# Scatter of the expert output rows to DRAM in the mixture-of-experts phase

A Trainium2 kernel in raw Bass, reviewed for correctness before it was run.

## The reference

~~~python
import jax, jax.numpy as jnp
from jax import lax
import numpy as np
D_MODEL = 1024
BATCH = 1
SEQ = 1024
DEPTH = 1
EPS = 1e-6
RWKV_HEADS = 8
RWKV_HEAD_DIM = 64
D_RWKV = RWKV_HEADS * RWKV_HEAD_DIM
DECAY_LORA = 64
AAA_LORA = 64
GATE_LORA = 128
LN_X_EPS = 64e-5
MLA_HEADS = 8
QK_NOPE_DIM = 64
QK_ROPE_DIM = 32
QK_HEAD_DIM = QK_NOPE_DIM + QK_ROPE_DIM
V_HEAD_DIM = 64
D_MLA = MLA_HEADS * V_HEAD_DIM
Q_LORA = 256
KV_LORA = 128
ROPE_THETA = 10000.0
Q_BLOCK = 128
RWKV_COLS = 3 * D_RWKV + DECAY_LORA + AAA_LORA + GATE_LORA
MLA_COLS = Q_LORA + KV_LORA + QK_ROPE_DIM
N_BRANCHES = 2
D_IN = RWKV_COLS + MLA_COLS + N_BRANCHES * D_MODEL
D_BRANCH = 512
N_GROUPS = 4
EXPERTS_PER_GROUP = 8
N_EXPERTS = N_GROUPS * EXPERTS_PER_GROUP
TOP_K = 2
D_EXPERT = 256
kernel_name = "hybrid_rwkv7_mla_hmoe_adaln_block"
def rmsnorm(x, g):
    xf = x.astype(jnp.float32)
    y = xf * lax.rsqrt(jnp.mean(xf * xf, axis=-1, keepdims=True) + EPS)
    return (y * g.astype(jnp.float32)).astype(x.dtype)
def modulate(h, shift, scale):
    return h * (1 + scale[:, None, :]) + shift[:, None, :]
def token_shift(z):
    return jnp.pad(z, ((0, 0), (1, 0), (0, 0)))[:, :-1]
def rope(x, cos, sin):
    x1, x2 = jnp.split(x, 2, axis=-1)
    return jnp.concatenate([x1 * cos - x2 * sin, x2 * cos + x1 * sin], axis=-1)
def rwkv7_scan(r, w, k, v, kk, b):
    bsz, _, nh, n = r.shape
    xs = tuple(jnp.moveaxis(t.astype(jnp.float32), 1, 0) for t in (r, w, k, v, kk, b))
    def step(state, inp):
        r_t, w_t, k_t, v_t, kk_t, b_t = inp
        sa = jnp.einsum('bhij,bhj->bhi', state, -kk_t)
        state = (state * w_t[:, :, None, :]
                 + sa[..., None] * b_t[:, :, None, :]
                 + v_t[..., None] * k_t[:, :, None, :])
        y = jnp.einsum('bhij,bhj->bhi', state, r_t)
        return state, y
    state0 = jnp.zeros((bsz, nh, n, n), jnp.float32)
    _, ys = lax.scan(step, state0, xs)
    return jnp.moveaxis(ys, 0, 1)
def rwkv7_branch(z, mu, w0, w_decay_up, a0, w_a_up, w_g_up, k_k, k_a, r_k, ln_w, ln_b):
    bsz, s, _ = z.shape
    z = z + (token_shift(z) - z) * mu
    zr, zk, zv, zw, za, zg = jnp.split(
        z, [D_RWKV, 2 * D_RWKV, 3 * D_RWKV, 3 * D_RWKV + DECAY_LORA,
            3 * D_RWKV + DECAY_LORA + AAA_LORA], axis=-1)
    w_log = -jax.nn.softplus(-(w0 + jnp.tanh(zw) @ w_decay_up)) - 0.5
    decay = jnp.exp(-jnp.exp(w_log.astype(jnp.float32)))
    a = jax.nn.sigmoid(a0 + za @ w_a_up)
    g = jax.nn.sigmoid(zg) @ w_g_up
    heads = lambda t: t.reshape(bsz, s, RWKV_HEADS, RWKV_HEAD_DIM)
    kk = heads(zk * k_k).astype(jnp.float32)
    kk = kk / jnp.maximum(jnp.sqrt(jnp.sum(kk * kk, axis=-1, keepdims=True)), 1e-12)
    k = zk * (1 + (a - 1) * k_a)
    r_h, k_h, v_h, a_h = heads(zr), heads(k), heads(zv), heads(a)
    y = rwkv7_scan(r_h, heads(decay), k_h, v_h, kk, kk * a_h)
    mean = jnp.mean(y, axis=-1, keepdims=True)
    var = jnp.mean(jnp.square(y - mean), axis=-1, keepdims=True)
    y = ((y - mean) * lax.rsqrt(var + LN_X_EPS)).reshape(bsz, s, D_RWKV)
    y = (y * ln_w.astype(jnp.float32) + ln_b.astype(jnp.float32)).astype(z.dtype)
    bonus = jnp.sum(r_h * k_h * r_k, axis=-1, keepdims=True) * v_h
    return (y + bonus.reshape(bsz, s, D_RWKV)) * g
def causal_attention(q, k, v):
    bsz, s, nh, dv = v.shape
    q = q.transpose(0, 2, 1, 3)
    k = k.transpose(0, 2, 1, 3)
    v = v.transpose(0, 2, 1, 3)
    scale = QK_HEAD_DIM ** -0.5
    kpos = jnp.arange(s)
    def block(i):
        start = i * Q_BLOCK
        qb = lax.dynamic_slice_in_dim(q, start, Q_BLOCK, axis=2)
        sc = jnp.einsum('bhqd,bhkd->bhqk', qb, k).astype(jnp.float32) * scale
        qpos = start + jnp.arange(Q_BLOCK)
        sc = jnp.where(kpos[None, :] <= qpos[:, None], sc, -jnp.inf)
        p = jax.nn.softmax(sc, axis=-1).astype(v.dtype)
        return jnp.einsum('bhqk,bhkd->bhqd', p, v)
    o = lax.map(block, jnp.arange(s // Q_BLOCK))
    return o.transpose(1, 0, 3, 2, 4).reshape(bsz, s, nh, dv)
def mla_branch(z, cos, sin, g_q_a, w_uq, g_kv_a, w_ukv, q_norm, k_norm):
    bsz, s, _ = z.shape
    zq, zkv, zpe = jnp.split(z, [Q_LORA, Q_LORA + KV_LORA], axis=-1)
    q = (rmsnorm(zq, g_q_a) @ w_uq).reshape(bsz, s, MLA_HEADS, QK_HEAD_DIM)
    kv = (rmsnorm(zkv, g_kv_a) @ w_ukv).reshape(bsz, s, MLA_HEADS, QK_NOPE_DIM + V_HEAD_DIM)
    k_nope, v = jnp.split(kv, [QK_NOPE_DIM], axis=-1)
    k_pe = jnp.broadcast_to(zpe[:, :, None, :], (bsz, s, MLA_HEADS, QK_ROPE_DIM))
    k = jnp.concatenate([k_nope, k_pe], axis=-1)
    q = rmsnorm(q, q_norm)
    k = rmsnorm(k, k_norm)
    q = jnp.concatenate([q[..., :QK_NOPE_DIM], rope(q[..., QK_NOPE_DIM:], cos, sin)], axis=-1)
    k = jnp.concatenate([k[..., :QK_NOPE_DIM], rope(k[..., QK_NOPE_DIM:], cos, sin)], axis=-1)
    o = causal_attention(q, k, v)
    return o.reshape(bsz, s, D_MLA)
def hier_moe(h, w_rg, b_rg, w_re, b_re, w_e_gate, w_e_up, w_e_down):
    bsz, s, d = h.shape
    t = h.reshape(-1, d)
    g_logits = (t @ w_rg).astype(jnp.float32) + b_rg.astype(jnp.float32)
    p_group = jax.nn.softmax(g_logits, axis=-1)
    g_idx = jnp.argmax(g_logits, axis=-1)
    p_g = jnp.take_along_axis(p_group, g_idx[:, None], axis=-1)
    e_logits = ((t @ w_re).astype(jnp.float32) + b_re.astype(jnp.float32)).reshape(
        -1, N_GROUPS, EXPERTS_PER_GROUP)
    e_in_group = jnp.take_along_axis(e_logits, g_idx[:, None, None], axis=1)[:, 0]
    p_e = jax.nn.softmax(e_in_group, axis=-1)
    top_w, top_i = lax.top_k(p_e, TOP_K)
    top_w = top_w / jnp.sum(top_w, axis=-1, keepdims=True) * p_g
    expert_id = g_idx[:, None] * EXPERTS_PER_GROUP + top_i
    combine = jnp.sum(jax.nn.one_hot(expert_id, N_EXPERTS, dtype=jnp.float32)
                      * top_w[..., None], axis=1).astype(t.dtype)
    out = jnp.zeros_like(t)
    for e in range(N_EXPERTS):
        hid = jax.nn.silu(t @ w_e_gate[e]) * (t @ w_e_up[e])
        out = out + combine[:, e:e + 1] * (hid @ w_e_down[e])
    return out.reshape(bsz, s, d)
def setup_inputs(seed: int = 0) -> dict:
    key = jax.random.key(seed)
    ks = iter(jax.random.split(key, 40))
    L = DEPTH
    nrm = lambda shape, scale: jax.random.normal(next(ks), shape, jnp.float32) * scale
    gain = lambda shape: 1.0 + nrm(shape, 0.02)
    x = nrm((BATCH, SEQ, D_MODEL), 1.0)
    c = nrm((BATCH, D_MODEL), 1.0)
    offset = jax.random.randint(next(ks), (BATCH, 1), 0, 4096, dtype=jnp.int32)
    positions = (offset + jnp.arange(SEQ, dtype=jnp.int32)[None, :]).astype(jnp.int32)
    return {
        'x': x,
        'c': c,
        'positions': positions,
        'w_ada': nrm((L, D_MODEL, 6 * D_MODEL), D_MODEL ** -0.5),
        'b_ada': nrm((L, 6 * D_MODEL), 0.01),
        'g_norm_mix': gain((L, D_MODEL)),
        'w_in': nrm((L, D_MODEL, D_IN), D_MODEL ** -0.5),
        'mu_shift': jax.random.uniform(next(ks), (L, RWKV_COLS), jnp.float32),
        'w0': -2.0 + nrm((L, D_RWKV), 0.5),
        'w_decay_up': nrm((L, DECAY_LORA, D_RWKV), 0.5 * DECAY_LORA ** -0.5),
        'a0': nrm((L, D_RWKV), 0.1),
        'w_a_up': nrm((L, AAA_LORA, D_RWKV), AAA_LORA ** -0.5),
        'w_g_up': nrm((L, GATE_LORA, D_RWKV), GATE_LORA ** -0.5),
        'k_k': 0.85 + nrm((L, D_RWKV), 0.05),
        'k_a': 1.0 + nrm((L, D_RWKV), 0.05),
        'r_k': nrm((L, RWKV_HEADS, RWKV_HEAD_DIM), 0.1),
        'ln_x_w': gain((L, D_RWKV)),
        'ln_x_b': nrm((L, D_RWKV), 0.01),
        'g_q_a': gain((L, Q_LORA)),
        'w_uq': nrm((L, Q_LORA, MLA_HEADS * QK_HEAD_DIM), Q_LORA ** -0.5),
        'g_kv_a': gain((L, KV_LORA)),
        'w_ukv': nrm((L, KV_LORA, MLA_HEADS * (QK_NOPE_DIM + V_HEAD_DIM)), KV_LORA ** -0.5),
        'q_norm': gain((L, QK_HEAD_DIM)),
        'k_norm': gain((L, QK_HEAD_DIM)),
        'w_branch': nrm((L, N_BRANCHES, D_BRANCH, D_MODEL), D_BRANCH ** -0.5),
        'w_out': nrm((L, D_MODEL, D_MODEL), D_MODEL ** -0.5),
        'g_norm_ffn': gain((L, D_MODEL)),
        'w_router_group': nrm((L, D_MODEL, N_GROUPS), D_MODEL ** -0.5),
        'b_router_group': nrm((L, N_GROUPS), 0.01),
        'w_router_expert': nrm((L, D_MODEL, N_EXPERTS), D_MODEL ** -0.5),
        'b_router_expert': nrm((L, N_EXPERTS), 0.01),
        'w_e_gate': nrm((L, N_EXPERTS, D_MODEL, D_EXPERT), D_MODEL ** -0.5),
        'w_e_up': nrm((L, N_EXPERTS, D_MODEL, D_EXPERT), D_MODEL ** -0.5),
        'w_e_down': nrm((L, N_EXPERTS, D_EXPERT, D_MODEL), D_EXPERT ** -0.5),
    }
def reference(x, c, positions, w_ada, b_ada, g_norm_mix, w_in, mu_shift, w0, w_decay_up,
              a0, w_a_up, w_g_up, k_k, k_a, r_k, ln_x_w, ln_x_b, g_q_a, w_uq, g_kv_a,
              w_ukv, q_norm, k_norm, w_branch, w_out, g_norm_ffn, w_router_group,
              b_router_group, w_router_expert, b_router_expert, w_e_gate, w_e_up, w_e_down):
    freqs = ROPE_THETA ** (-(jnp.arange(0, QK_ROPE_DIM, 2, dtype=jnp.float32) / QK_ROPE_DIM))
    ang = positions.astype(jnp.float32)[..., None] * freqs
    cos = jnp.cos(ang)[:, :, None, :].astype(x.dtype)
    sin = jnp.sin(ang)[:, :, None, :].astype(x.dtype)
    for l in range(DEPTH):
        mod = jax.nn.silu(c) @ w_ada[l] + b_ada[l]
        sh_m, sc_m, gt_m, sh_f, sc_f, gt_f = jnp.split(mod, 6, axis=-1)
        h = modulate(rmsnorm(x, g_norm_mix[l]), sh_m, sc_m)
        z = h @ w_in[l]
        z_rwkv, z_mla, z_gates = jnp.split(z, [RWKV_COLS, RWKV_COLS + MLA_COLS], axis=-1)
        y_rwkv = rwkv7_branch(z_rwkv, mu_shift[l], w0[l], w_decay_up[l], a0[l], w_a_up[l],
                              w_g_up[l], k_k[l], k_a[l], r_k[l], ln_x_w[l], ln_x_b[l])
        y_mla = mla_branch(z_mla, cos, sin, g_q_a[l], w_uq[l], g_kv_a[l], w_ukv[l],
                           q_norm[l], k_norm[l])
        gate_rwkv, gate_mla = jnp.split(jax.nn.sigmoid(z_gates), N_BRANCHES, axis=-1)
        merged = gate_rwkv * (y_rwkv @ w_branch[l, 0]) + gate_mla * (y_mla @ w_branch[l, 1])
        x = x + gt_m[:, None, :] * (merged @ w_out[l])
        h2 = modulate(rmsnorm(x, g_norm_ffn[l]), sh_f, sc_f)
        x = x + gt_f[:, None, :] * hier_moe(h2, w_router_group[l], b_router_group[l],
                                            w_router_expert[l], b_router_expert[l],
                                            w_e_gate[l], w_e_up[l], w_e_down[l])
    return x
_drawn_inputs = setup_inputs
def setup_inputs(seed=0):
    import zlib
    import numpy as np
    out = dict(_drawn_inputs(seed))
    spreads = {}
    factors = {'g_norm_mix': 2.694,
     'ln_x_w': 26.588,
     'ln_x_b': 53.543,
     'g_q_a': 8.0,
     'g_kv_a': 4.365,
     'q_norm': 7.934,
     'k_norm': 8.0,
     'b_router_group': 64.0,
     'b_router_expert': 25.446,
     'k_k': 6.107,
     'g_norm_ffn': 3.892}
    for name, (base, spread) in spreads.items():
        noise = np.random.default_rng([zlib.crc32(name.encode()), seed]).standard_normal(out[name].shape)
        drawn = base * np.exp(spread * noise) if base else spread * noise
        out[name] = __import__('jax').numpy.asarray(drawn.astype(out[name].dtype))
    for name, factor in factors.items():
        out[name] = (out[name] * factor).astype(out[name].dtype)
    return out
~~~

## The kernel before

This version passed the check below.

Parts that the change does not touch are left out, as marked.

~~~python
import math
from contextlib import ExitStack, contextmanager
import numpy as np
import concourse.bass as bass
from concourse import mybir
P = 128
D = 1024
SEQ = 1024
KD = D // P
NT = SEQ // P
EPS = 1e-6
HEADS = 8
N = 64
D_RWKV = HEADS * N
CT = D_RWKV // P
RWKV_COLS = 3 * D_RWKV + 64 + 64 + 128
RT = RWKV_COLS // P
LN_EPS = 64e-5
Q_LORA, KV_LORA, ROPE = 256, 128, 32
MLA_COLS = Q_LORA + KV_LORA + ROPE
QKD = 96
GATE0 = RWKV_COLS + MLA_COLS
NE, NG, EPG, FE = 32, 4, 8, 256
B = 2
NW = 3
PIECE = 2
LANE = 32
ROOM = 3 * LANE
FIXED = NE * ROOM // P
UNIT = 64
NOVER = 32
NPASS = FIXED + NOVER // B
SURE = FIXED
WB = 5
AHEAD = 4
XSLOTS = 3
YSLOTS = 4
ROUND = 1.5 * 2.0 ** 23
CHUNK = 64
LEVELS = [2, 4, 8, 16, 32]
DECAY = -math.exp(-0.5)
# ... lines 42 to 45 left out
ALU = mybir.AluOpType
ACT = mybir.ActivationFunctionType
AX = mybir.AxisListType
CONST = {}
# ... lines 50 to 54 left out
NCONST = _at
# ... lines 56 to 73 left out
RCOL = {}
# ... lines 75 to 79 left out
NRCOL = _at
# ... lines 81 to 88 left out
NORM_SUM, NORM_BACK = CT * 32, CT * P
# ... lines 90 to 96 left out
PCOL = {}
# ... lines 98 to 101 left out
NPCOL = _at
# ... lines 103 to 139 left out
def build(nc, x, c, w_ada, b_ada, g_norm_mix, g_norm_ffn, w_decay_up, w_a_up, w_g_up, g_q_a, w_uq, g_kv_a,
          w_ukv, w_out, w_e_gate, w_e_up, w_e_down, pcol, w_rwkv, w_mla, w_gates, w_br, pos, w_router, b_router,
          qk_gain, consts, route, norm_sel, out):
    h_dram = nc.dram_tensor("h_spill", (P, KD * SEQ), f32, kind="Internal").ap()
    mod_dram = nc.dram_tensor("mod_rows", (1, 6 * D), f32, kind="Internal").ap()
    qk_dram = nc.dram_tensor("qk_cols", (QKD, 2 * HEADS * SEQ), f32, kind="Internal").ap()
    v_dram = nc.dram_tensor("value_rows", (P, NT * D_RWKV), f32, kind="Internal").ap()
    yr_dram = nc.dram_tensor("rwkv_rows", (P, CT * SEQ), f32, kind="Internal").ap()
    h2_dram = nc.dram_tensor("h2_rows", (SEQ, D), f32, kind="Internal").ap()
    y_dram = nc.dram_tensor("expert_rows", (2 * SEQ, D), f32, kind="Internal").ap()
    ctx = ExitStack()
    with ctx:
        def sb(st, name, shape, dt=f32):
            return st.enter_context(nc.sbuf_tensor(name, shape, dt))
        here, before = [], []
        held = [ctx.enter_context(ExitStack()) for _ in range(2)]
        gu_in = [ctx.enter_context(nc.semaphore(f"gu_in{i}")) for i in range(WB)]
        dn_in = [ctx.enter_context(nc.semaphore(f"dn_in{i}")) for i in range(WB)]
        xg_in = [ctx.enter_context(nc.semaphore(f"xg_in{i}")) for i in range(XSLOTS)]
        r_in = [ctx.enter_context(nc.semaphore(f"r_in{i}")) for i in range(2 * NT)]
        w_in7 = [ctx.enter_context(nc.semaphore(f"w_in7{i}")) for i in range(2)]
        h_in7 = [ctx.enter_context(nc.semaphore(f"h_in7{i}")) for i in range(KD // PIECE)]
        mod_out = ctx.enter_context(nc.semaphore("mod_out"))
        y_out4 = ctx.enter_context(nc.semaphore("y_out4"))
        pair_in = [ctx.enter_context(nc.semaphore(f"pair_in{i}")) for i in range(HEADS // 2)]
        qk_out = ctx.enter_context(nc.semaphore("qk_out"))
        v_out = [ctx.enter_context(nc.semaphore(f"v_out{i}")) for i in range(2)]
# ... lines 167 to 169 left out
        def sem(st, name):
            here.append(held[0].enter_context(nc.semaphore(name)))
# ... lines 172 to 187 left out
        CH = 2 * D // 512
        R0, K0, V0, WA, GL = 0, CT, 2 * CT, 3 * CT, 3 * CT + 1
        ps = ctx.enter_context(nc.psum_tensor("ps", [P, 8, 512], f32))
# ... lines 191 to 194 left out
        YTM = sb(ctx, "YTM", [P, CT, SEQ])
# ... lines 196 to 213 left out
        QK = 2 * HEADS
# ... lines 215 to 227 left out
        SH_M, SC_M = mod[:, 0:D], mod[:, D:2 * D]
        w_ada_v = w_ada[0].rearrange("(p k) n -> p k n", k=KD)
        QUARTERS = [slice(32 * j, 32 * j + 32) for j in range(CH)]
# ... lines 231 to 269 left out
        def three(out, wt, mov, k, kn):
            nc.tensor.matmul(out, wt[0], mov[0], start=(k == 0), stop=False)
            nc.tensor.matmul(out, wt[0], mov[1], start=False, stop=False)
            return nc.tensor.matmul(out, wt[1], mov[0], start=False, stop=(k == kn - 1))
        with phase() as st:
            wbuf0 = alias("wbuf0", [P, KD, CH, 512], f32)
# ... lines 276 to 321 left out
            HALVES = range(2 * RT)
# ... lines 323 to 793 left out
        with phase() as st:
# ... lines 795 to 797 left out
            rn = sb(st, "rn", [P, 256])
            buf = sb(st, "kbuf", [P, 2, SEQ])
            one_ka = sb(st, "one_ka", [P, CT])
            to_heads = sel[:, 0:NORM_SUM].rearrange("p (c m) -> p c m", c=CT)
# ... lines 802 to 808 left out
            with nc.Block() as block:
# ... lines 810 to 824 left out
                def _(act):
# ... lines 826 to 831 left out
                    for c_ in range(CT):
# ... lines 833 to 838 left out
                        if c_ >= 2:
                            act.wait_ge(k_s, c_ - 1)
                        nc.scalar.activation(buf[:, c_ % 2], aa[:, c_], ACT.Identity, scale=PC("k_a", c_),
                                             bias=one_ka[:, c_:c_ + 1]).then_inc(buf_s, 1)
                    nc.scalar.activation(Z(GL), Z(GL), ACT.Sigmoid)
                @block.vector
                def _(dve):
# ... lines 846 to 850 left out
                    for c_ in range(CT):
# ... lines 852 to 857 left out
                        dve.wait_ge(kk_s, c_ + 1)
                        nc.vector.tensor_tensor(Z(K0 + c_), Z(K0 + c_), buf[:, c_ % 2], ALU.mult).then_inc(k_s, 1)
                        nc.vector.tensor_tensor(aa[:, c_], aa[:, c_], kk[:, c_], ALU.mult)
                    rows2.add_bias(dve, CH)
# ... lines 862 to 908 left out
        with phase() as st:
# ... lines 910 to 924 left out
            S = sb(st, "S", [P, 2, CT, N])
# ... lines 926 to 942 left out
            PER = dict(cum=4, pre=2, ex=3, rk=1, mul=4, ce=2, dg=2, trv=1, bon=1, trn=1, trc=2, tokv=1, bon_ev=1,
# ... lines 944 to 950 left out
            NL = len(LEVELS)
            BATCHES = (slice(0, 5), slice(5, 6), slice(6, 7), slice(7, 8))
            TURN = tuple(IB_ for IB_ in ((6, 7), (6, 7), (6, 7), (0, 1), (6, 7), (0, 1), (6, 7), (0, 1)))
            USED = (None, 0, 1, None, 2, 3, 4, 5)
# ... lines 955 to 965 left out
            IB, AB, YB, EB = (0, 1), (2, 3), (4, 5), (6, 7)
            CHROWS = (slice(0, CHUNK), slice(CHUNK, P))
# ... lines 968 to 971 left out
            PERIODS = range(-1, NT + 1)
# ... lines 973 to 976 left out
            with nc.Block() as block:
# ... lines 978 to 1348 left out
                def _(pe):
# ... lines 1350 to 1468 left out
                    def inner_outputs(q, part):
                        if part == 0 and q:
                            wait("y_ev", q - 1, 1)
                        for h in range(HEADS):
                            c_ = h // 2
                            at = slice(c_ * N, (c_ + 1) * N)
                            for rows in CHROWS:
                                if part == 0:
                                    nc.tensor.matmul(ps[rows, YB[h % 2], at], mats[rows, q % 2, h, 1], wu[rows, h, 1],
                                                     start=(c_ == 0), stop=False, skip_group_check=True)
                                else:
                                    m = nc.tensor.matmul(ps[rows, YB[h % 2], at], mats[rows, q % 2, h, 3],
                                                         tok_rows(q, 2, h)[rows], start=False, stop=False,
                                                         skip_group_check=True)
                        if part:
                            m.then_inc(sm["yi"], 1)
                    def state_inputs(q, part):
                        if part == 0:
                            wait("mp_ev", q, 2)
                        for c_ in range(CT):
                            at = slice(c_ * N, (c_ + 1) * N)
                            for ch, rows in enumerate(CHROWS):
                                for h in (2 * c_, 2 * c_ + 1):
                                    half = head(h)[1]
                                    if part == 0:
                                        nc.tensor.matmul(ps[half, AB[ch], at], tok_rows(q, 0, h)[rows], wu[rows, h, 1],
                                                         start=(c_ == 0), stop=False, skip_group_check=True)
                                    else:
                                        m = nc.tensor.matmul(ps[half, AB[ch], at], tok_rows(q, 1, h)[rows],
                                                             tok_rows(q, 2, h)[rows], start=False, stop=False,
                                                             skip_group_check=True)
                        if part:
                            m.then_inc(sm["si"], 1)
                    def state(q, ch):
# ... lines 1503 to 1506 left out
                        for h in range(HEADS):
                            c_, half = head(h)
                            m = nc.tensor.matmul(ps[half, AB[ch], c_ * N:(c_ + 1) * N], mt[half, ch, c_], S[half, ch, c_],
                                                 start=False, stop=(c_ == CT - 1), skip_group_check=True)
                        m.then_inc(sm["st"], 1)
                    def state_outputs(q, ch):
# ... lines 1513 to 1515 left out
                        for h in range(HEADS):
                            c_, half = head(h)
                            m = nc.tensor.matmul(ps[rows, YB[h % 2], c_ * N:(c_ + 1) * N], pt[half, c_, rows],
                                                 S[half, ch, c_], start=False, stop=(c_ == CT - 1), skip_group_check=True)
                        if ch:
                            m.then_inc(sm["y"], 1)
# ... lines 1522 to 1621 left out
        KLATE = 3
        SPLITS = [None, None] + list(range(KLATE, KD))
        SPLIT_AT = 24
# ... lines 1625 to 1628 left out
        with ExitStack():
            with phase() as st:
# ... lines 1631 to 1654 left out
                NU = len(units)
# ... lines 1656 to 1669 left out
                with nc.Block() as block:
# ... lines 1671 to 1680 left out
                    def _(pe):
                        def scores(u):
# ... lines 1683 to 1686 left out
                            for h, i, o in units[u]:
# ... lines 1688 to 1695 left out
                                diag = ps[:, 2 * (u % 2) + end // 512, end % 512:end % 512 + P]
                                nc.tensor.matmul(diag, q, kT_[:, i * P:(i + 1) * P], start=True, stop=False)
                                nc.tensor.matmul(diag, identr[:], causalr[:], start=False, stop=True).then_inc(s_mm, 1)
                        def turn(u):
                            pe.wait_ge(e_s, first[u + 1])
# ... lines 1701 to 1837 left out
        with phase() as st:
            s7 = ExitStack()
            M = alias("M", [P, 2, KD, SEQ])
            G = sb(s7, "G", [P, 2, KD, SEQ])
# ... lines 1842 to 1867 left out
            N_GATES = 2 * KD
# ... lines 1869 to 1903 left out
            def _(pe):
# ... lines 1905 to 1919 left out
                with pe.Fori(1, KD) as i:
                    for br in range(2):
                        gate_tile(i, br, False)
                def branch_tile(i, b, first):
                    pe.wait_ge(w_lo, 2 * i + (b - 1 + N_GATES))
# ... lines 1925 to 1940 left out
                with pe.Fori(1, KD // 2) as i:
                    for b in range(2):
                        branch_tile(i, b, False)
                pe.wait_ge(mer, 2 * KD - 2)
                def row_transposes(u):
# ... lines 1946 to 2049 left out
                    for br in range(2):
                        weights(br, 2 * i + (br + 1))
                weights(0, N_GATES - 1)
                dve.wait_ge(v_hi, 1)
                low_part(v_lo7[:], YTM[:], vh).then_inc(v_lo, 1)
                weights(1, N_GATES)
                def merge(i, b):
                    m = 2 * i + b
                    g = [G[:, br, bass.ds(m, 1)].rearrange("p a n -> p (a n)") for br in range(2)]
                    for br in range(2):
                        dve.wait_ge(g_ev, N_GATES)
                        dve.wait_ge(b_mm, 2 * m + (br + 1))
                        nc.vector.tensor_tensor(g[br], g[br], flat(ps[:, 4 * b + 2 * br:4 * b + 2 * br + 2]),
                                                ALU.mult).then_inc(mer, 1)
                    dve.wait_ge(mer, 2 * m + 2)
                    nc.vector.tensor_tensor(g[0], g[0], g[1], ALU.add).then_inc(m_add, 1)
                def merged(m):
                    dve.wait_ge(m_hi, m + 1)
                    g = [g_[:, bass.ds(m, 1)].rearrange("p a n -> p (a n)") for g_ in (ml, G[:, 0], mh)]
                    low_part(*g).then_inc(m_lo, 1)
                def out_weights(k):
                    dve.wait_ge(wo_hi, k + 1)
                    low_part(wo_l[:, k], hraw[:, 1, k], wo_h(k)).then_inc(wo_lo, 1)
                with dve.Fori(0, KD // 2 - 1) as i:
                    for b in range(2):
                        merge(i, b)
                        weights(b, 2 * i + (b + N_GATES + 1))
                        merged(2 * i + b)
                for b in range(2):
                    merge(KD // 2 - 1, b)
                    out_weights(2 * b)
                    out_weights(2 * b + 1)
                    merged(KD - 2 + b)
                for k in range(CT, KD):
                    out_weights(k)
                dve.wait_ge(gt_in, 16)
                dve.wait_ge(x_in7, 16)
                dve.wait_ge(mods, 64)
                def logits(u):
                    dve.wait_ge(lmm, u + 1)
                    nc.vector.tensor_tensor(lg[:, u], ps[:, 6, 0:NG + NE], br_[:], ALU.add).then_inc(lg_s, 1)
                for t in range(NT):
                    dve.wait_ge(o_mm, t + 1)
                    if t >= 2:
                        dve.wait_ge(ssq, t - 1)
                    tmp = wraw[:, t % 2]
                    nc.vector.tensor_tensor(tmp, flat(ps[:, 2 * (t % 2):2 * (t % 2) + 2]),
                                            gt, ALU.mult).then_inc(o_ev, 1)
                    dve.wait_ge(o_ev, t + 1)
                    nc.vector.tensor_tensor(x1[:, t], x1[:, t], tmp, ALU.add).then_inc(o_add, 1)
                    col = ss[:, t:t + 1]
                    dve.wait_ge(ssq, t + 1)
                    nc.vector.tensor_scalar(col, col, 1.0 / D, EPS, ALU.mult, ALU.add).then_inc(msq, 1)
                    dve.wait_ge(root, t + 1)
                    nc.vector.reciprocal(col, col).then_inc(inv, 1)
                    if t >= 3:
                        dve.wait_ge(h2_out[t % 3], 16 * (t // 3))
                        dve.wait_ge(tr, 2 * (t - 2))
                    dve.wait_ge(inv, t + 1)
                    nc.vector.scalar_tensor_tensor(h2[:, t % 3], x1[:, t], col, scf[:], ALU.mult, ALU.mult)\
                      .then_inc(h2_mid, 1)
                    dve.wait_ge(h2_mid, t + 1)
                    nc.vector.tensor_tensor(h2[:, t % 3], h2[:, t % 3], shf, ALU.add).then_inc(h2_s, 1)
                    if t:
                        logits(t - 1)
                logits(NT - 1)
            s7.close()
            table = sb(st, "table", [1, NOVER + 1], i32)
            rt = sb(st, "rt", [P, NRCOL])
            g1 = sb(st, "g1", [P, NT, NG])
            gsum = sb(st, "gsum", [P, NT])
            blk = sb(st, "blk", [P, NE])
            inc = sb(st, "inc", [P, NE])
            m1 = sb(st, "m1", [P, 4, NT])
            rowp = sb(st, "rowp", [P, 2, NT])
            tbf = sb(st, "tbf", [1, NOVER + 1])
            idx = sb(st, "idx", [P, NPASS + 2], i32)
            home = sb(st, "home", [P, NPASS + 2], i32)
            homef = sb(st, "homef", [P, 2, NPASS + 2])
            now = sb(st, "now", [P, 2], i32)
            dn = sb(st, "dn", [P, WB, 2, D])
            rows = alias("rows", [P, 2 * NT, D], f32)
            gu = sb(st, "gu", [P, WB, 2, KD, FE])
            xg = sb(st, "xg", [P, XSLOTS, D])
            row_is = alias("row_is", [P, 2, NT, P], f32)
            each = alias("each", [P, 8, NT, NE], f32)
            xT = sb(st, "xT", [P, 2, KD, P])
            block_is = alias("block_is", [P, 2, NT, NPASS + 2], f32)
            sg = sb(st, "sg", [P, 2, FE])
            hid = sb(st, "hid", [P, 2, FE])
            cmp_ = alias("cmp", [1, NOVER * NE], f32)
            hidT = sb(st, "hidT", [P, 2, 2, P])
            gt = sb(st, "gt9", [P, D])
            e1, e2, both, beyond, rank = (each[:, i] for i in range(5))
            hot = each[:, 5:7]
            sel, upto = (each[:, i].rearrange("p t e -> p (t e)") for i in (2, 7))
            yo = YTM
            dch, ge, gx, mm8, tb_s, one_s, idx_mm, idx_s, rt_in, cleared = sems(
                st, "dch8", "ge", "gx", "mm8", "tb_s", "one_s", "idx_mm", "idx_s", "rt_in", "cleared")
            gt_in, xt_s, xt_ev, gmm, sg_s, hid_mid, hid_s, ht, ht_ev, dmm, y_ev, turned, all_out, acc, o_out, home_s, listed, chosen, stored, \
                over_gu, over_dn = sems(
                st, "gt_in9", "xt_s", "xt_ev", "gmm", "sg_s9", "hid_mid", "hid_s", "ht", "ht_ev", "dmm", "y_ev9",
                "turned", "all_out", "acc", "o_out", "home_s", "listed", "chosen", "stored", "over_gu", "over_dn")
            y_out = slots(st, "y_out9", YSLOTS)
            wg_v = w_e_gate[0].rearrange("e (p k) n -> p e k n", k=KD)
            wu_v = w_e_up[0].rearrange("e (p k) n -> p e k n", k=KD)
            wd_v = w_e_down[0].rearrange("e (p k) n -> p e k n", k=2)
            GB = (2, 3)
            IDX = 5
            def R(name):
                a, b = RCOL[name]
                return rt[:, a:b]
            def expert(m, c_):
                return 4 * (m // 3) + (4 * (m % 3) + c_) // 3
            def last_pass(e):
                return 3 * (e // 4) + (0, 1, 2, 2)[e % 4]
            OVER_W = tuple((NE + b) % WB for b in range(B))
            OVER_FREE = max(last_pass(NE + b - WB) for b in range(B))
            def steps(eng):
                eng.wait_ge(tb_s, 1)
                return eng.value_load(table[0:1, NOVER:NOVER + 1], min_val=1, max_val=NOVER // B)
            def arrived(eng, sem_, experts, unit):
                for e in sorted(set(experts)):
                    eng.wait_ge(sem_[e % WB], unit * (e // WB + 1))
            @block.sync
            def _(sp):
                def load_gate_up(e):
                    for half, view in enumerate((wg_v, wu_v)):
                        sp.dma_start(gu[:, e % WB, half], view[:, e]).then_inc(gu_in[e % WB], 16)
                def load_down(e):
                    sp.dma_start(dn[:, e % WB], wd_v[:, e]).then_inc(dn_in[e % WB], 16)
                sp.wait_ge(o_mm, NT)
                sp.dma_start(rt[:], route).then_inc(rt_in, 16)
                load_gate_up(0)
                load_down(0)
                sp.wait_ge(h2_s, NT)
                sp.dma_start(h2_v[NT - 1], h2[:, (NT - 1) % 3]).then_inc(h2_out[(NT - 1) % 3], 16)
                for e in range(1, WB):
                    load_gate_up(e)
                    load_down(e)
                sp.wait_ge(idx_s, 1)
                sp.dma_start(gt[:], mod_dram[:, 5 * D:6 * D].broadcast_to([P, D])).then_inc(gt_in, 16)
                for e in range(WB, NE):
                    sp.wait_ge(gmm, last_pass(e - WB) + 1)
                    load_gate_up(e)
                    sp.wait_ge(dmm, 2 * last_pass(e - WB) + 2)
                    load_down(e)
                n = steps(sp)
                with sp.Fori(0, n) as i:
                    for b in range(B):
                        e = sp.value_load(table[0:1, bass.ds(B * i + b, 1)], min_val=0, max_val=NE - 1)
                        w = OVER_W[b]
                        sp.wait_ge(over_gu, i + 1)
                        for half, view in enumerate((wg_v, wu_v)):
                            sp.dma_start(gu[:, w, half], view[:, bass.ds(e, 1)].rearrange("p a k n -> p (a k) n"))\
                              .then_inc(gu_in[w], 16)
                        sp.wait_ge(over_dn, i + 1)
                        sp.dma_start(dn[:, w], wd_v[:, bass.ds(e, 1)].rearrange("p a k n -> p (a k) n"))\
                          .then_inc(dn_in[w], 16)
            @block.gpsimd
            def _(pool):
                def fetch(col, buf):
                    pool.indirect_dma_start(
                        out=xg[:, buf], out_offset=None, in_=h2_dram,
                        in_offset=bass.IndirectOffsetOnAxis(ap=col.bitcast(u32), axis=0),
                        bounds_check=SEQ - 1, oob_is_err=False).then_inc(xg_in[buf], 16)
                def send(col, buf):
                    pool.indirect_dma_start(
                        out=y_dram, out_offset=bass.IndirectOffsetOnAxis(ap=col.bitcast(u32), axis=0),
                        in_=yo[:, buf], in_offset=None,
                        bounds_check=2 * SEQ - 1, oob_is_err=False).then_inc(y_out[buf], 16)
                clear_signals_of_last_phase(pool)
                pool.wait_ge(h2_s, NT)
                nc.gpsimd.memset(xg[:], 0.0).then_inc(cleared, 1)
                pool.wait_ge(cleared, 1)
                for b in range(3):
                    pool.wait_ge(h2_out[b], 16 * len(range(b, NT, 3)))
                pool.wait_ge(idx_s, 1)
                for m in range(FIXED + 1):
                    if m >= XSLOTS:
                        pool.wait_ge(xt_s, 2 * (m - XSLOTS) + 2)
                    fetch(idx[:, m:m + 1], m % XSLOTS)
                    if m == XSLOTS:
                        pool.wait_ge(home_s, 1)
                    if m >= XSLOTS + 2:
                        j = m - XSLOTS - 2
                        pool.wait_ge(y_ev, 2 * j + 2)
                        send(home[:, j:j + 1], j % YSLOTS)
                for j in range(FIXED - XSLOTS - 1, FIXED):
                    pool.wait_ge(y_ev, 2 * j + 2)
                    send(home[:, j:j + 1], j % YSLOTS)
                n = steps(pool)
                with pool.Fori(0, n) as i:
                    pool.wait_ge(xt_s, 2 * i + (2 * FIXED + 2))
                    nc.gpsimd.tensor_copy(now[:, 0:1], idx[:, bass.ds(i + (FIXED + 1), 1)]).then_inc(listed, 1)
                    pool.wait_ge(listed, 2 * i + 1)
                    pool.sem_inc(chosen, 1)
                    fetch(now[:, 0:1], 0)
                    pool.wait_ge(y_out[0], i * 16 + 16 * (FIXED // YSLOTS))
                    pool.sem_inc(chosen, 1)
                    nc.gpsimd.tensor_copy(now[:, 1:2], home[:, bass.ds(i + FIXED, 1)]).then_inc(listed, 1)
                    pool.wait_ge(listed, 2 * i + 2)
                    pool.sem_inc(chosen, 1)
                    pool.wait_ge(y_ev, 2 * i + (2 * FIXED + 2))
                    pool.sem_inc(chosen, 1)
                    send(now[:, 1:2], 0)
                    pool.sem_inc(chosen, 1)
            @block.tensor
            def _(pe):
                pe.wait_ge(ge, 3)
                nc.tensor.matmul(ps[:, 6, 0:NT * NE], R("behind"), sel, start=True, stop=False)
                pe.wait_ge(ge, 4)
                nc.tensor.matmul(ps[:, 7, 0:NE], C("ones"), upto.rearrange("p (e t) -> p e t", t=NT)[:, :, NT - 1],
                                 start=True, stop=True)
                nc.tensor.matmul(ps[:, 6, 0:NT * NE], C("ones"), upto, start=False, stop=True).then_inc(mm8, 1)
                for i in range(2):
                    pe.wait_ge(one_s, i + 1)
                    for t in range(NT):
                        m = nc.tensor.matmul(ps[:, IDX, 0:NPASS + 2], row_is[:, i, t], block_is[:, i, t],
                                             start=(i == 0 and t == 0), stop=(i == 1 and t == NT - 1))
                m.then_inc(idx_mm, 1)
                def row_transposes(m, buf, par, count, free=None):
                    pe.wait_ge(xg_in[buf], count)
                    if par is not None:
                        pe.wait_ge(xt_ev, par)
                    rows = xg[:, buf].rearrange("p (q k) -> p k q", k=KD)
                    for g in range(2):
                        for j in range(4):
                            last = nc.tensor.transpose(ps[:, g, j * P:(j + 1) * P], rows[:, 4 * g + j], C("ident"))
                            if free is not None and g == j == 0:
                                last.then_inc(free, 1)
                        last.then_inc(xt_s, 1)
                def hidden_transposes(m, b):
                    pe.wait_ge(hid_s, m + 1)
                    hrows = hid[:, b].rearrange("p (q k) -> p k q", k=2)
                    for k in range(2):
                        last = nc.tensor.transpose(ps[:, 4, k * P:(k + 1) * P], hrows[:, k], C("ident"))
                    last.then_inc(ht, 1)
                def fixed_gate_up(m, ks):
                    b = m % 2
                    if 0 in ks:
                        pe.wait_ge(xt_ev, 2 * m + 2)
                        if m >= 2:
                            pe.wait_ge(hid_s, m - 1)
                        arrived(pe, gu_in, [expert(m, c_) for c_ in range(4)], 32)
                    for k in ks:
                        for c_ in range(4):
                            part = slice(LANE * c_, LANE * (c_ + 1))
                            last = nc.tensor.matmul(ps[part, GB[b]], xT[:, b, k, part],
                                                    gu[:, expert(m, c_) % WB, :, k],
                                                    start=(k == 0), stop=(k == KD - 1))
                            if m == OVER_FREE + 2 and k == c_ == 0:
                                last.then_inc(over_dn, 1)
                    if KD - 1 in ks:
                        last.then_inc(gmm, 1)
                def fixed_down(m):
                    b = m % 2
                    pe.wait_ge(ht_ev, m + 1)
                    arrived(pe, dn_in, [expert(m, c_) for c_ in range(4)], 16)
                    for half in range(2):
                        if m:
                            pe.wait_ge(y_ev, 2 * m + half - 1)
                        for k in range(2):
                            for c_ in range(4):
                                part = slice(LANE * c_, LANE * (c_ + 1))
                                last = nc.tensor.matmul(ps[part, 6 + half], hidT[:, b, k, part],
                                                        dn[:, expert(m, c_) % WB, k, half * 512:(half + 1) * 512],
                                                        start=(k == 0), stop=(k == 1))
                        last.then_inc(dmm, 1)
                def gate_up(i):
                    pe.wait_ge(xt_ev, 2 * i + (2 * FIXED + 2))
                    pe.wait_ge(hid_s, i + FIXED)
                    for b in range(B):
                        pe.wait_ge(gu_in[OVER_W[b]], i * 32 + 32 * ((NE + b) // WB + 1))
                    for k in range(KD):
                        for b in range(B):
                            part = slice(UNIT * b, UNIT * (b + 1))
                            last = nc.tensor.matmul(ps[part, GB[0]], xT[:, 0, k, part], gu[:, OVER_W[b], :, k],
                                                    start=(k == 0), stop=(k == KD - 1))
                    last.then_inc(gmm, 1)
                def down(i):
                    pe.wait_ge(ht_ev, i + (FIXED + 1))
                    for b in range(B):
                        pe.wait_ge(dn_in[OVER_W[b]], i * 16 + 16 * ((NE + b) // WB + 1))
                    for half in range(2):
                        pe.wait_ge(y_ev, 2 * i + (2 * FIXED + half - 1))
                        for k in range(2):
                            for b in range(B):
                                part = slice(UNIT * b, UNIT * (b + 1))
                                last = nc.tensor.matmul(ps[part, 6 + half], hidT[:, 0, k, part],
                                                        dn[:, OVER_W[b], k, half * 512:(half + 1) * 512],
                                                        start=(k == 0), stop=(k == 1))
                        last.then_inc(dmm, 1)
                row_transposes(0, 0, None, 16)
                for m in range(FIXED):
                    fixed_gate_up(m, range(0, 4))
                    if m:
                        hidden_transposes(m - 1, (m - 1) % 2)
                    row_transposes(m + 1, (m + 1) % XSLOTS, 2 * m + 2, 16 * ((m + 1) // XSLOTS + 1),
                                   over_gu if m == OVER_FREE + 1 else None)
                    fixed_gate_up(m, range(4, 8))
                    if m:
                        fixed_down(m - 1)
                hidden_transposes(FIXED - 1, (FIXED - 1) % 2)
                fixed_down(FIXED - 1)
                n = steps(pe)
                with pe.Fori(0, n) as i:
                    gate_up(i)
                    row_transposes(i + (FIXED + 1), 0, 2 * i + (2 * FIXED + 2), i * 16 + 16 * (FIXED // XSLOTS + 2),
                                   over_gu)
                    hidden_transposes(i + FIXED, 0)
                    down(i)
                    nc.tensor.transpose(ps[:, 4, 0:P], C("ident"), C("ident")).then_inc(over_dn, 1)
            @block.scalar
            def _(act):
                act.wait_ge(ge, 1)
                nc.scalar.activation(g1[:], g1[:], ACT.Exp).then_inc(gx, 1)
                act.wait_ge(ge, 2)
                nc.scalar.activation(m1[:, 2], m1[:, 2], ACT.Exp).then_inc(gx, 1)
                def rows_in(m, b, free=None):
                    if free is not None:
                        act.wait_ge(gmm, free)
                    for g in range(2):
                        act.wait_ge(xt_s, 2 * m + (g + 1))
                        nc.scalar.activation(xT[:, b, 4 * g:4 * g + 4].rearrange("p a n -> p (a n)"),
                                             ps[:, g], ACT.Copy).then_inc(xt_ev, 1)
                def gates(m, b):
                    act.wait_ge(gmm, m + 1)
                    nc.scalar.activation(sg[:, b], ps[:, GB[b], 0:FE], ACT.Sigmoid).then_inc(sg_s, 1)
                def hidden_out(m, b):
                    act.wait_ge(ht, m + 1)
                    nc.scalar.activation(hidT[:, b].rearrange("p a n -> p (a n)"), ps[:, 4, 0:2 * P], ACT.Copy)\
                      .then_inc(ht_ev, 1)
                rows_in(0, 0)
                for m in range(FIXED):
                    if m:
                        hidden_out(m - 1, (m - 1) % 2)
                    rows_in(m + 1, (m + 1) % 2, m if m else None)
                    gates(m, m % 2)
                hidden_out(FIXED - 1, (FIXED - 1) % 2)
                n = steps(act)
                with act.Fori(0, n) as i:
# ... lines 2392 to 2395 left out
                    act.sem_inc(turned, 1)
                act.wait_ge(y_out[0], n * 16 + 16 * (FIXED // YSLOTS))
                act.sem_inc(turned, 1)
                for b in range(1, YSLOTS):
                    act.wait_ge(y_out[b], 16 * (FIXED // YSLOTS))
                act.sem_inc(all_out, 1)
            @block.vector
            def _(dve):
                V = nc.vector
# ... lines 2405 to 2407 left out
                G, E = lg[:, :, 0:NG], lg[:, :, NG:]
# ... lines 2409 to 2487 left out
                def hidden(m, b, before):
# ... lines 2489 to 2493 left out
                    nc.vector.tensor_tensor(hid[:, b], sg[:, b], ps[:, GB[b], FE:2 * FE], ALU.mult)\
                      .then_inc(hid_s, 1)
                def rows_out(m, buf, count):
                    if count is not None:
                        dve.wait_ge(y_out[buf], count)
                    for half in range(2):
                        cols = slice(half * 512, (half + 1) * 512)
                        dve.wait_ge(dmm, 2 * m + (half + 1))
                        nc.vector.tensor_tensor(yo[:, buf, cols], ps[:, 6 + half], gt[:, cols], ALU.mult)\
                          .then_inc(y_ev, 1)
                for m in range(FIXED):
# ... lines 2505 to 2534 left out
OUT_SHAPE = (1, SEQ, D)
def kernel(**inputs):
    import concourse.bacc as bacc
    from concourse.bass_utils import run_bass_kernel_spmd
    arrays = lay_out(inputs)
    nc = bacc.Bacc("TRN2", target_bir_lowering=False, num_devices=1)
    args = {n: nc.dram_tensor(n, a.shape, mybir.dt.from_np(a.dtype), kind="ExternalInput").ap()
            for n, a in arrays.items()}
    out = nc.dram_tensor("out", OUT_SHAPE, f32, kind="ExternalOutput").ap()
# ... lines 2544 to 2547 left out
~~~

## The change

Each expert pass leaves 128 gated output rows in a slot of `yo`. The Pool queue scatters them to their (token, choice) rows of `y_dram` with an indirect DMA. The scatter now carries an add as its compute op, so a row is accumulated into its destination instead of replacing it. Slots, offsets, bounds check and completion semaphores stay as they were.

~~~diff
--- before.py
+++ after.py
@@ -2216,9 +2216,9 @@
                 def send(col, buf):
                     pool.indirect_dma_start(
                         out=y_dram, out_offset=bass.IndirectOffsetOnAxis(ap=col.bitcast(u32), axis=0),
                         in_=yo[:, buf], in_offset=None,
-                        bounds_check=2 * SEQ - 1, oob_is_err=False).then_inc(y_out[buf], 16)
+                        bounds_check=2 * SEQ - 1, oob_is_err=False, compute_op=ALU.add).then_inc(y_out[buf], 16)
                 clear_signals_of_last_phase(pool)
                 pool.wait_ge(h2_s, NT)
                 nc.gpsimd.memset(xg[:], 0.0).then_inc(cleared, 1)
                 pool.wait_ge(cleared, 1)
~~~

## The check

The check is the build for the chip, then a run in the instruction-level simulator with its race detector on. The run must end, and the outputs must be finite and agree with the reference within bounds. The ways it can end:

A. it passes
B. a data race: two accesses to the same memory (SBUF, PSUM or DRAM) that nothing orders, a PSUM bank conflict among them
C. a semaphore race: a wait that different increments can meet, or an increment or clear that is not ordered with a wait and can change what the wait sees
D. deadlock or hang: instructions wait on each other for ever, whether the build finds the cycle, the simulator stops, or the run times out
E. NaN or inf turns up in an output or on the way
F. wrong values: finite, but they differ from the reference by more than the check allows
G. a read of memory that was never written or still holds another tile's data, or an access out of bounds
H. the build refuses the kernel: no space, an operand or instruction that the hardware rules do not allow, or a check of the builder such as low-precision accumulation
I. the chip stops the program with an error

## The review, before the run

**What the change does.** `send` previously stored rows. With `compute_op=ALU.add`, each in-bounds destination row is read, added to and written back. `y_dram` therefore becomes an input of every `send`, and the main question is what it holds before the first one.

**Initial contents of `y_dram` (least trusted).**
- It is declared as `nc.dram_tensor("expert_rows", (2 * SEQ, D), f32, kind="Internal")`, so the host supplies no data.
- In the shown code its only writer is `send`. The Pool's `nc.gpsimd.memset(xg[:], 0.0)` clears the gather slots in SBUF, not this tensor.
- The earlier version needed no clear. There are 2 * 1024 = 2048 (token, choice) rows, and each is stored once, in a fixed pass or an overflow pass. A hidden zero fill would have been pointless.
- Take `send(home[:, 0:1], 0)`, the first scatter. Every valid lane names a row nobody has written. The simulator fills such memory with NaN, and NaN + value is NaN.
- The same holds for all 24 fixed passes and every overflow trip, because no row is visited after a good store. All 2048 rows end as NaN.
- After `all_out`, the last stage loads these rows through `rows` and adds them to `x1` to form the output. Every token has two such rows, so the whole output is lost.

**Duplicates and concurrent accumulates.** Up to four sends may be in flight, one per `YSLOTS` slot, and nothing orders their read-modify-writes. The Trainium skill (DMA: Bandwidth & Descriptors) says an accumulate can lose another write to the same bytes, and that indices must be unique within one DMA. The destinations are disjoint rows: plain overlapping scatters already passed the race detector and the value check. Padding lanes are dropped by `bounds_check=2 * SEQ - 1, oob_is_err=False`. No new overlap arises.

**Slot reuse of `yo`.** `rows_out` waits on `y_out[buf]` before writing a slot, and `send` waits `y_ev >= 2 * j + 2`, both halves. Unchanged and safe.

**Semaphore counts.** The add does not alter the increment of 16.
- Slot 0 gets j = 0, 4, ..., 20, six sends, or 96. The loop waits `i * 16 + 16 * (FIXED // YSLOTS)` = 96 + 16i, which matches.
- The Activation queue's final waits, 96 + 16n for slot 0 and 96 for slots 1 to 3, also match.
- There is no new wait, so no deadlock and no new semaphore race.

**Legality.** The scatter is issued from `nc.gpsimd`. The skill ties accumulate during DMA to the software descriptor path, which is this one. Source and destination are both f32, so there is no cast. A row is 1024 elements, within the 2048 that the skill gives for the compute unit. A refusal by the build looks unlikely.

**Reader of `y_dram`.** The final loads remain behind `all_out`, which follows every `y_out` count. That order also covers the accumulate's write.

**Numerics.** Had the tensor been zero, each row would be 0 + value and the result unchanged. Finite wrong values would need stale finite contents, which a fresh simulator run does not provide.

**Which way it shows.** The fault is a read of unwritten DRAM. The fill value makes it visible as NaN in `y_dram`, then in the loaded rows or the output. A separate refusal of the read itself is the main alternative.

Chances: A 8%, B 6%, C 1%, D 1%, E 64%, F 4%, G 11%, H 4%, I 1%.

Forecast: E.

## The result

The version produced NaN or inf.

~~~text
NonfiniteError: expert_rows has 131072 nan elements, 100%
~~~

## Why

**The fault.** The changed line is `bounds_check=2 * SEQ - 1, oob_is_err=False, compute_op=ALU.add).then_inc(y_out[buf], 16)`. Before the change, `send` only wrote to `y_dram`. With the add, each destination row is also an input: it is read, the row of `yo[:, buf]` is added, and the sum is written back.

`y_dram` is declared as `nc.dram_tensor("expert_rows", (2 * SEQ, D), f32, kind="Internal")`. Nothing loads it from the host, and in the printed code `send` is its only writer. The Pool's `nc.gpsimd.memset(xg[:], 0.0)` clears the gather slots in SBUF, a different memory. The simulator fills memory never written with NaN, so the first accumulate computes NaN plus a finite value, which is NaN.

**The order of events.**
1. The Pool queue gathers rows into `xg`. The engines compute pass 0 and `rows_out` puts the gated result into `yo[:, 0]`.
2. At `m = XSLOTS + 2`, `j` is 0. The Pool waits `y_ev` at 2 and issues `send(home[:, 0:1], 0)`.
3. That send is the first access to `y_dram` in the printed code, and it accumulates onto rows that hold the fill.

**The count.** The message names `expert_rows` and 131072 elements. That is 128 * 1024, the size of one send, 128 lanes of `D` = 1024, and also of one final load of 128 rows. The whole tensor has 2048 * 1024 = 2097152 elements. So the check stopped on 128 rows' worth of data and not on a scan of the full tensor. One final load of 128 rows of `y_dram` into `rows` fits, because by then all its rows are NaN.

**The repair.** No repaired version is shown. The smallest one is to drop `compute_op=ALU.add`, which gives back the earlier line `bounds_check=2 * SEQ - 1, oob_is_err=False).then_inc(y_out[buf], 16)`. That version is reported to have passed the check. It cures the fault, since a plain store does not read its destination, and it loses nothing if each (token, choice) row is sent once.

If accumulation were wanted, `y_dram` would need zeros in all 2048 rows, and the Pool queue would have to be ordered after the completion of that clear before its first `send`, for example by a wait on its full completion count. Not run. It would add a write of 8 MiB to gain a sum with zero.

The offsets, the bounds check, the `y_out` and `y_ev` counts, the slot rotation and `memset(xg[:], 0.0)` have nothing to do with the fault.

**Not settled.** The message does not name the instruction at which the NaN was found. That each row is sent exactly once is inferred from 2 * SEQ rows and `TOP_K` = 2. No zero fill ahead of the sends is visible, and the message agrees that none took effect.

## On a chip

The fault would be there too: the Trainium skill (DMA: Bandwidth & Descriptors) describes an accumulating DMA as reading its destination and writing it later, so each expert row would become the old bytes plus the new value. What an internal DRAM tensor holds at the start on a chip is stated nowhere above, so the result could be wrong but finite, non-finite, or right by luck if the bytes were zero; not run.

## The review in hindsight

The review was right in both cause and letter. The deciding step was to treat the destination as an operand: "`y_dram` therefore becomes an input of every `send`", and then to look for an earlier writer. It found the declaration with `kind="Internal"`, saw that the Pool's memset clears `xg`, and concluded that "NaN + value is NaN".

Lines that could have held a clear were left out. It closed that gap by reasoning that plain stores covering every row made "a hidden zero fill" pointless. That was an inference, and the run agrees with it.

It also chose between E and G on sound ground, since here the fill of the unwritten f32 rows in DRAM shows up as NaN, while it kept a refusal of the read as the main alternative.

One point of detail: it followed the damage to "All 2048 rows end as NaN" and on to the final load. The tool's 131072 elements are the size of one final load of 128 rows, which fits that. The verdict does not depend on it.

## What to carry to other kernels

When a store becomes an accumulate, its destination becomes an input. Find the line that gives every destination byte its first value, and the wait that orders that line before the first accumulate. A tensor that was safe uninitialised because each row was overwritten once is no longer safe. Clearing a different buffer nearby, here the gather slots in SBUF, does not count.
